# A change to a kernel

A Trainium2 kernel in raw Bass for eight cores. Each change is traced through the code before it is run; then its result is given, and at the end why.

## The inputs

From the reference program:

~~~python
D_MODEL = 2048
BATCH = 8
SEQ = 2048
DEPTH = 1
MEM_LEN = 256
NORM_EPS = 1e-6
MIX_WIDTH = D_MODEL
POOL_WIDTH = MIX_WIDTH // 2
POOL_WINDOWS = (2, 4, 8, 16)
POOL_GROUP = POOL_WIDTH // len(POOL_WINDOWS)
RWKV_WIDTH = MIX_WIDTH - POOL_WIDTH
RWKV_HEAD = 64
RWKV_HEADS = RWKV_WIDTH // RWKV_HEAD
GN_EPS = 64e-5
DECAY_LORA = max(32, int(round(1.8 * RWKV_WIDTH ** 0.5 / 32)) * 32)
AAA_LORA = max(32, int(round(1.8 * RWKV_WIDTH ** 0.5 / 32)) * 32)
GATE_LORA = max(32, int(round(0.6 * RWKV_WIDTH ** 0.8 / 32)) * 32)
SHIFT_COLS = 3 * RWKV_WIDTH + DECAY_LORA + AAA_LORA + GATE_LORA
IN_COLS = POOL_WIDTH + SHIFT_COLS
XATTN_HEADS = 4
XATTN_HEAD_DIM = D_MODEL // XATTN_HEADS
MOE_GROUPS = 4
MOE_EXPERTS_PER_GROUP = 4
MOE_EXPERTS = MOE_GROUPS * MOE_EXPERTS_PER_GROUP
MOE_TOPK = 2
MOE_FF = D_MODEL // 4
kernel_name = "hybrid_pool_rwkv7_memxattn_hmoe"
def setup_inputs(seed: int = 0) -> dict:
    key = jax.random.key(seed)
    ks = iter(jax.random.split(key, 40))
    f32 = jnp.float32
    L, D, C = DEPTH, D_MODEL, RWKV_WIDTH
    def nrm(shape, scale):
        return jax.random.normal(next(ks), shape, f32) * scale
    def gain(shape, base=1.0):
        return base + 0.02 * jax.random.normal(next(ks), shape, f32)
    def unif(shape, lo, hi):
        return jax.random.uniform(next(ks), shape, f32, lo, hi)
    return {
        'x': nrm((BATCH, SEQ, D), 1.0),
        'mem': nrm((BATCH, MEM_LEN, D), 1.0),
        'norm_mix_g': gain((L, D)),
        'w_in': nrm((L, D, IN_COLS), D ** -0.5),
        'pool_w': nrm((L, len(POOL_WINDOWS), POOL_GROUP, POOL_GROUP), POOL_GROUP ** -0.5),
        'pool_scale': gain((L, POOL_WIDTH)),
        'rwkv_mu': unif((L, SHIFT_COLS), 0.0, 1.0),
        'rwkv_w0': unif((L, C), -6.5, -1.5),
        'rwkv_w2': nrm((L, DECAY_LORA, C), 0.5 * DECAY_LORA ** -0.5),
        'rwkv_a0': nrm((L, C), 0.1),
        'rwkv_a2': nrm((L, AAA_LORA, C), AAA_LORA ** -0.5),
        'rwkv_g2': nrm((L, GATE_LORA, C), GATE_LORA ** -0.5),
        'rwkv_k_k': gain((L, C), 0.85),
        'rwkv_k_a': gain((L, C)),
        'rwkv_r_k': nrm((L, RWKV_HEADS, RWKV_HEAD), 0.1),
        'rwkv_ln_w': gain((L, C)),
        'rwkv_ln_b': nrm((L, C), 0.02),
        'w_out': nrm((L, MIX_WIDTH, D), MIX_WIDTH ** -0.5),
        'norm_xattn_g': gain((L, D)),
        'norm_mem_g': gain((L, D)),
        'xattn_w_q': nrm((L, D, D), D ** -0.5),
        'xattn_w_kv': nrm((L, D, 2 * D), D ** -0.5),
        'xattn_w_o': nrm((L, D, D), D ** -0.5),
        'norm_ffn_g': gain((L, D)),
        'moe_w_group': nrm((L, D, MOE_GROUPS), D ** -0.5),
        'moe_b_group': nrm((L, MOE_GROUPS), 0.01),
        'moe_w_expert': nrm((L, D, MOE_EXPERTS), D ** -0.5),
        'moe_b_expert': nrm((L, MOE_EXPERTS), 0.01),
        'moe_w_gate': nrm((L, MOE_EXPERTS, D, MOE_FF), D ** -0.5),
        'moe_w_up': nrm((L, MOE_EXPERTS, D, MOE_FF), D ** -0.5),
        'moe_w_down': nrm((L, MOE_EXPERTS, MOE_FF, D), MOE_FF ** -0.5),
        'norm_final_g': gain((D,)),
    }
~~~

## The kernel

This version passes the check below. Parts that the changes do not touch are left out, as marked.

~~~python
import heapq
import numpy as np
import concourse.bass as bass
import concourse.mybir as mybir
from concourse.bass_utils import run_bass_kernel_spmd
from contextlib import ExitStack
F32 = mybir.dt.float32
BF16 = mybir.dt.bfloat16
I32 = mybir.dt.int32
AF = mybir.ActivationFunctionType
ALU = mybir.AluOpType
AX = mybir.AxisListType
IOA = bass.IndirectOffsetOnAxis
D = 2048
KC = 16
T = 2048
NTT = T // 128
CDEC = float(np.exp(-0.5))
WORDS = 53140
# ... lines 20 to 28 left out
class Buf:
    __slots__ = ("a", "w", "r", "p", "ps")
    def __init__(self, a=None):
        self.a, self.w, self.r, self.p = a, None, [], []
        self.ps = a is not None and a.space == "PSUM"
    def users(self):
        return ([self.w] if self.w is not None else []) + self.r + self.p
    def fresh(self):
        self.r = self.users()
        self.w, self.p = None, []
        return self
class Ring:
    def __init__(self, bufs):
        self.b, self.i = bufs, 0
    def next(self):
        b = self.b[self.i % len(self.b)]
        self.i += 1
        return b.fresh()
# ... lines 47 to 51 left out
class Sched:
    ENG = ("pe", "act", "dve", "pool", "sp")
    def __init__(self, nc, es, pre="", nslots=None):
# ... lines 55 to 57 left out
        self.sem = {e: es.enter_context(nc.semaphore(pre + "s_" + e)) for e in self.ENG}
        self.slots = {e: [es.enter_context(nc.semaphore(f"{pre}d_{e}{i}")) for i in range(n)] for e, n in nslots.items()}
        self.ops = []
        self.regions = []
    def op(self, eng, fn, dur, R=(), W=(), P=(), tbl=None, nbytes=0, after=(), bias=0.0, mode=None):
# ... lines 63 to 65 left out
        pr = set(after)
# ... lines 67 to 88 left out
    def mm(self, items, R=(), W=(), P=(), **kw):
# ... lines 90 to 115 left out
    def act(self, out, in_, func, R=(), W=(), P=(), **kw):
        n = fsz(in_)
        dur = (192 + 0.758 * n) if in_.space == "PSUM" else (203 + 0.833 * n)
        for v in kw.values():
            if not isinstance(v, float):
                dur += 60
        return self.op("act", lambda e: e.activation(out=out, in_=in_, func=func, **kw), dur, R, W, P, tbl=TBL.get(func))
    def tt(self, out, a, b, op, R=(), W=(), P=(), eng="dve"):
        n = fsz(out)
        ps = "PSUM" in (a.space, b.space)
        fast = out.dtype == BF16 and a.dtype == BF16 and b.dtype == BF16
        dur = self._dve(n, ps, fast) * (1.6 if eng == "pool" else 1)
        return self.op(eng, lambda e: e.tensor_tensor(out=out, in0=a, in1=b, op=op), dur, R, W, P)
    def stt(self, out, a, s, b, op0, op1, R=(), W=(), P=(), eng="dve"):
        n = fsz(out)
        dur = self._dve(n, "PSUM" in (a.space, b.space), False) * (1.6 if eng == "pool" else 1)
        return self.op(eng, lambda e: e.scalar_tensor_tensor(out=out, in0=a, scalar=s, in1=b, op0=op0, op1=op1), dur, R, W, P)
    def ts(self, out, a, s1, op0, s2=None, op1=None, R=(), W=(), P=(), eng="dve"):
        n = fsz(out)
        dur = (146 + 1.06 * n) if a.space == "PSUM" else 60 + 0.92 * n
        dur *= 1.6 if eng == "pool" else 1
        kw = dict(out=out, in0=a, scalar1=s1, scalar2=s2, op0=op0)
        if op1 is not None:
            kw["op1"] = op1
        return self.op(eng, lambda e: e.tensor_scalar(**kw), dur, R, W, P)
    def cp(self, out, a, R=(), W=(), P=(), eng="dve"):
        n = fsz(out)
        if eng == "act":
            return self.act(out, a, AF.Copy, R, W, P)
        dur = (146 + 1.06 * n) if a.space == "PSUM" else 60 + 0.6 * n
        return self.op(eng, lambda e: e.tensor_copy(out=out, in_=a), dur, R, W, P)
    def red(self, out, a, op, R=(), W=(), P=()):
        return self.op("dve", lambda e: e.tensor_reduce(out=out, in_=a, axis=AX.X, op=op), 60 + 1.23 * fsz(a), R, W, P)
    def memset(self, out, v, W=(), P=(), eng="dve"):
        return self.op(eng, lambda e: e.memset(out, v), 60 + 0.5 * fsz(out), (), W, P)
    def dma(self, eng, out, in_, R=(), W=(), P=(), **kw):
        n = 1
        for s in out.shape:
            n *= s
        nb = n * (4 if F32 in (out.dtype, in_.dtype) else 2)
        extra = {k: kw.pop(k) for k in list(kw) if k not in ("after", "bias")}
        return self.op(eng, lambda e: e.dma_start(out=out, in_=in_, **extra), 550.0 if eng == "pool" else 60.0, R, W, P, nbytes=nb, **kw)
    def alloc(self, off, n):
        b = Buf()
        for s, e, o in self.regions:
            if s < off + n and off < e:
                b.r += o.users()
        self.regions.append((off, off + n, b))
        return b
    def alias(self, b, subs):
        s, e = next((s, e) for s, e, o in self.regions if o is b)
        for x in subs:
            x.r = b.users()
            self.regions.append((s, e, x))
# ... lines 170 to 249 left out
    def emit(self):
# ... lines 251 to 256 left out
        for o in order:
# ... lines 258 to 278 left out
            for _, s, v, ck in toks:
                if kn.get(id(s), 0) >= v:
                    continue
                waits.append((s, v))
# ... lines 283 to 297 left out
        self.final = [(self.sem[e], cnt[e]) for e in self.ENG if cnt[e]] + [(s, v) for s, v, _ in slot_n.values()]
# ... lines 299 to 305 left out
class Al:
    def __init__(self, S, big, start, end):
        self.S, self.big, self.top, self.end = S, big, start, end
    def _b(self, w):
        b = self.S.alloc(self.top, w)
        a = self.big[:, self.top:self.top + w]
        self.top += w
        assert self.top <= self.end, (self.top, self.end)
        return b, a
    def f32(self, n):
        b, a = self._b(n)
        b.a = a
        return b
    def bf16(self, n):
        b, a = self._b((n + 1) // 2)
        b.a = a.bitcast(BF16)[:, 0:n]
        return b
    def f32s(self, k, n):
        return Ring([self.f32(n) for _ in range(k)])
    def bf16s(self, k, n):
        return Ring([self.bf16(n) for _ in range(k)])
# ... lines 327 to 333 stand in the diff
NCST = 932
QT = 512
HS = [slice(0, 64), slice(64, 128)]
def bc(ap, shape, dim):
    return ap.unsqueeze(dim).to_broadcast(shape)
def build(stop=99, fallback=True):
    nc = bass.Bass("TRN2", target_bir_lowering=False)
    def din(name, shape):
        return nc.dram_tensor(name, list(shape), F32, kind="ExternalInput").ap()
    def dint(name, shape, dt=BF16):
        return nc.dram_tensor(name, list(shape), dt, kind="Internal").ap()
    x = din("x", [T, D])
    mem = din("mem", [256, D])
    w_rkv = din("w_rkv", [24, 128, 2048])
    w_pl = din("w_pl", [8, 128, 2048])
# ... lines 349 to 354 left out
    w_qT = din("w_qT", [D, D])
    w_kv = din("w_kv", [32, 128, 2048])
    w_o = din("w_o", [D, D])
    w_r = din("w_r", [128, 16 * 20])
    b_r = din("b_r", [1, 20])
    wg_l = din("wg_l", [16, 4, 128, 2048])
# ... lines 361 to 367 stand in the diff
    out = nc.dram_tensor("out", [T, D], F32, kind="ExternalOutput").ap()
# ... lines 369 to 377 stand in the diff
        S = Sched(nc, es)
# ... lines 379 to 385 stand in the diff
        mSI, mL = al.bf16(128), al.bf16(64)
# ... lines 387 to 393 stand in the diff
        idx.a, flgi.a = idx.a.bitcast(I32), flgi.a.bitcast(I32)
        sst2 = al.f32s(3, 8)
# ... lines 396 to 414 left out
        S.memset(onesb.a, 1.0, W=[onesb])
# ... lines 416 to 424 left out
        def pvc(name, j=0):
            c = PV[name] + j
# ... lines 427 to 459 stand in the diff
        def rstd_from(st):
            S.act(st.a[:, 1:2], st.a[:, 0:1], AF.Ln, R=[st, pv], P=[st], scale=1.0 / D, bias=pvc("epsn"))
            return S.act(st.a[:, 2:3], st.a[:, 1:2], AF.Exp, R=[st], P=[st], scale=-0.5)
        def evac(dst, ps, R, W=(), P=()):
            tog[0] += 1
            if tog[0] % 2:
                return S.act(dst, ps, AF.Copy, R=R, W=W, P=P)
# ... lines 467 to 495 stand in the diff
        Wp = m.bf16s(2, 1024)
        Np = m.bf16s(2, QT)
        Zr, Sb = m.f32s(2, 64), m.bf16s(4, 64)
        bonr = m.f32s(2, QT)
# ... lines 500 to 565 stand in the diff
                lo = 2 * sh - 1
                S.tt(dst.a[:, lo:16 + QT], src.a[:, lo:16 + QT], src.a[:, lo - sh:16 + QT - sh], ALU.add, R=[src], W=[dst])
                src, sh, n = dst, sh * 2, n + 1
# ... lines 569 to 575 left out
            if cc == 1:
                pw3 = r3(st_["pw"].a, 2)
                for db in range(2):
# ... lines 579 to 581 left out
                    mx = mixr.next()
                    S.act(mx.a, b.a, AF.Copy, R=[b, pv], W=[mx], scale=pvc("pool_scale", gi * 2 + db))
# ... lines 584 to 611 stand in the diff
            S.op("dve", lambda e: e.tensor_tensor_scan(out=tC.a, data0=rmask.a, data1=tS.a, initial=0.0, op0=ALU.mult, op1=ALU.add), 1260.0,
                 R=[rmask, tS], W=[tC])
# ... lines 614 to 620 left out
            S.act(tP.a, tC.a, AF.Exp, R=[tC], W=[tP], scale=CDEC)
            n3 = r3(tN.a, 8)
# ... lines 623 to 629 stand in the diff
            S.tt(B3[:, :, 0:64], r3(tA.a, 8), r3(tP.a, 8), ALU.mult, R=[tA, tP], P=[BK])
            S.tt(B3[:, :, 64:128], r3(tX.a, 8), r3(tP.a, 8), ALU.mult, R=[tX, tP], P=[BK])
# ... lines 632 to 640 left out
        def quad(dst, lf, rf, n, st=True, sp_=True, cr=range(8)):
            return [(dst(h, c), lf(h, c), rf(h, c), st, sp_) for c in cr for h in range(2)]
        def st_solve(u):
            U = units[u]
            AR, BK, vb = U["AR"], U["BK"], U["vb"]
            A3, B3, V3 = r3(AR.a, 8), r3(BK.a, 8), r3(vb.a, 8)
            NB, KB = NBr.next(), KBr.next()
# ... lines 648 to 672 left out
            V_3, K3, T3 = r3(tr[0].a, 8), r3(KB.a, 8), None
# ... lines 674 to 696 left out
            S.mm(quad(lambda h, c: P8[HS[h], c, 0:64], lambda h, c: NB3[HS[h], c, 0:64], lambda h, c: TB3[HS[h], c, :], 64) +
                 quad(lambda h, c: P8[HS[h], c, 64:128], lambda h, c: NB3[HS[h], c, 0:64], lambda h, c: NB3[HS[h], c, 64:128], 64), R=[NB, tr[1]], W=[pair])
# ... lines 699 to 713 stand in the diff
                cza = bkc.a[:, 64 * (c + 1) % 512:64 * (c + 1) % 512 + 64]
                it = [(cza[HS[h], :], B3[HS[h], c, :], K3[HS[h], c, 0:64], True, False) for h in range(2)]
                it += [(cza[HS[h], :], C3[HS[h], c, :], V3[HS[h], c, :], False, Sp is None) for h in range(2)]
# ... lines 717 to 723 stand in the diff
                    S.stt(Z.a, chain["Z"].a, chain["G"][0], cza, ALU.mult, ALU.add, R=[chain["Z"], chain["G"][1], bkc], W=[Z])
                it = []
                for h in range(2):
# ... lines 727 to 729 left out
                    it.append((y, K3[HS[h], c, 0:64], N3[HS[h], c, 64:128], Sp is None, False))
                    it.append((y, V3[HS[h], c, :], K3[HS[h], c, 64:128], False, True))
# ... lines 732 to 744 stand in the diff
            S.act(ysq.a, b.a, AF.Ln, R=[b, pv], W=[ysq], scale=1.0 / 64, bias=pvc("epsg"))
            S.act(ysq.a, ysq.a, AF.Exp, R=[ysq], W=[ysq], scale=-0.5)
# ... lines 747 to 760 stand in the diff
                if 2 <= u:
                    st_chain(u - 2)
                    st_y(u - 2)
                if 1 <= u <= 32:
                    st_solve(u - 1)
# ... lines 766 to 850 stand in the diff
            h2T = d_.f32(16 * 128)
            wrg = d_.f32(16 * 32)
# ... lines 853 to 877 left out
            def routing(bt, lgb, rsb):
# ... lines 879 to 942 left out
                for j in range(4):
                    o_ = b.a[:, j * 24:(j + 1) * 24]
# ... lines 945 to 962 left out
            def recast(o):
                nj[0] += 1
                while (nj[1] - len(ejobs)) * 120 < nj[0] * nj[1] and ejobs:
                    d_, s_, bs = ejobs.pop(0)
                    S.dma("pool", d_, s_, P=[bs], after=[o])
            for tt in range(NTT):
                rows = slice(tt * 128, (tt + 1) * 128)
                (hbb, hq), st = hbs[tt % 3], sst.next()
# ... lines 971 to 981 stand in the diff
                for db in range(4):
                    b = dps.next()
                    ds_ = slice(db * 512, (db + 1) * 512)
# ... lines 985 to 993 left out
                hT3 = r3(hT.a, 16)
                transposes([xb.a[:, k * 128:(k + 1) * 128] for k in range(16)], hT3, [xb], P=[hT], ring=dps)
# ... lines 996 to 1002 stand in the diff
                              accum_out=st.a[:, 4 + h:5 + h])
                S.op("dve", lambda e, st=st: e.reciprocal(out=st.a[:, 8:12], in_=st.a[:, 4:8]), 100.0, R=[st], P=[st])
                for h in range(4):
                    S.ts(Eb.a[:, h * 256:(h + 1) * 256], E32.a[:, h * 256:(h + 1) * 256], st.a[:, 8 + h:9 + h], ALU.mult, R=[E32, st], P=[Eb])
                ET3 = r3(ET.a, 8)
                transposes([Eb.a[:, k * 128:(k + 1) * 128] for k in range(8)], ET3, [Eb], P=[ET], ring=dps)
# ... lines 1009 to 1015 stand in the diff
                S.act(jka, hb, AF.Square, R=hq, W=[E32], P=[st], accum_out=st.a[:, 12:13])
                S.act(st.a[:, 13:14], st.a[:, 12:13], AF.Ln, R=[st, pv], P=[st], scale=1.0 / D, bias=pvc("epsn"))
# ... lines 1018 to 1036 left out
        if stop >= 5:
# ... lines 1038 to 1043 left out
            S.ts(idf.a, tb[:, :, 1], -1e6, ALU.mult, 1e6, ALU.add, R=[tab], W=[idf])
            S.tt(idf.a, idf.a, tb[:, :, 0], ALU.add, R=[idf, tab], W=[idf])
            S.cp(idx.a, idf.a, R=[idf], W=[idx])
# ... lines 1047 to 1062 stand in the diff
            eps_ = Ring(bank)
            outd = [Buf() for _ in range(24)]
            bk, XE = {}, {}
# ... lines 1066 to 1068 left out
            def gather(b):
# ... lines 1070 to 1077 left out
                dst = []
# ... lines 1079 to 1098 left out
            def finish_bucket(b):
                y, yq, ei = bk[b]
                st = sst2.next()
# ... lines 1102 to 1109 left out
            for e in range(16):
                bs = members(e)
# ... lines 1112 to 1117 left out
                for ffc in range(4):
                    pg, pu = eps_.next(), eps_.next()
                    for k, pp in ((0, pg), (1, pu)):
                        w = piece(k, e, ffc)
                        w3 = r3(w.a, 16)
# ... lines 1123 to 1127 left out
                for db in range(4):
                    w = piece(2, e, db)
                    w3 = r3(w.a, 4)
                    ds_ = slice(db * 512, (db + 1) * 512)
                    for j, b in enumerate(bs):
                        y, yq, _ = bk[b]
# ... lines 1134 to 1147 left out
        if stop >= 5 and fallback:
            fv = nc.values_load(flgi.a[0:1, 0:1], min_val=0, max_val=1, skip_runtime_bounds_check_because="a comparison gives 0 or 1")
            with nc.If(fv > 0):
                with nc.Fori(0, NTT) as it:
# ... lines 1152 to 1154 left out
                    y, xn, XT, gt, hid, sb = f_.f32(D), f_.bf16(D), f_.bf16(D), f_.f32(16), f_.bf16(512), f_.bf16(128)
# ... lines 1156 to 1170 left out
                    for e in range(16):
                        ws = []
# ... lines 1173 to 1177 left out
                        for f in range(4):
                            fs = slice(f * 128, (f + 1) * 128)
                            bs = [bank2.next(), bank2.next()]
# ... lines 1181 to 1185 left out
                        for db in range(4):
                            b = bank2.next()
                            ds_ = slice(db * 512, (db + 1) * 512)
# ... lines 1189 to 1205 left out
def host_consts(inp):
# ... lines 1207 to 1209 left out
    def col(v, n):
        return np.ascontiguousarray(np.asarray(v, f).reshape(n, 128).T)
    mu = np.asarray(inp["rwkv_mu"][0], f)
    for k, src, n in (("pool_scale", "pool_scale", 8), ("w0", "rwkv_w0", 8), ("a0", "rwkv_a0", 8), ("k_k", "rwkv_k_k", 8), ("k_a", "rwkv_k_a", 8),
                      ("ln_w", "rwkv_ln_w", 8), ("ln_b", "rwkv_ln_b", 8), ("r_k", "rwkv_r_k", 8)):
# ... lines 1215 to 1230 left out
    tt = np.arange(16)
    for gi, w in enumerate((2, 4, 8, 16)):
# ... lines 1233 to 1237 left out
    for c in range(20):
        cst[c::32, 912 + c] = 1.0
    rm = np.ones((128, QT), f)
# ... lines 1241 to 1247 stand in the diff
    f = np.float32
    w_in = np.asarray(inp["w_in"][0], f)
    def blocks(w):
        n = w.shape[1] // 128
        return w.reshape(16, 128, n, 128).transpose(2, 1, 0, 3).reshape(n, 128, 2048)
    shared = dict(
        w_pl=blocks(w_in[:, 0:1024]), w_rkv=blocks(w_in[:, 1024:4096]), w_lo=w_in[:, 4096:4384].reshape(16, 128, 288).transpose(1, 0, 2).reshape(128, 16 * 288),
# ... lines 1255 to 1267 left out
def kernel(**inputs):
    inp = {k: np.asarray(v) for k, v in inputs.items()}
# ... lines 1270 to 1273 left out
~~~

## The check

Each version is built for the chip and then run in the instruction-level simulator with its race detector on. The run must end, and the outputs must be finite and agree with the reference within bounds. A version can fail by a data race, a semaphore race, a deadlock, NaN or inf, wrong values, a read of memory that it has not written, or a refusal by the build. The simulator fills memory that was never written with NaN and refuses most reads of bytes that still belong to an earlier tile. The race detector takes semaphore waits and drains, with what follows from them, as order. Queue order serves between TensorE's matmuls and transposes, except in the row-tile case below; on another engine it does not order a compute instruction's write after an earlier compute instruction's read, whatever the distance. It also counts as data races, when nothing orders them, two engines on one PSUM bank and 32-partition quadrant, reads included; two matmuls from different row tiles of one tiling mode into one bank and quadrant; and two Pool instructions in which different Q7 cores both read or both write the same 16 partitions, the cores being counted from each operand's start partition. A wait on an engine's compute instruction covers its earlier compute instructions. Most reads of SBUF or PSUM bytes last written under another tensor's name are refused, padding included.

## Change 1, to the kernel above

~~~diff
--- before.py
+++ after.py
@@ -327,7 +327,7 @@
 def r3(ap, a):
     return ap.rearrange("p (a b) -> p a b", a=a)
 PV = dict(pool_scale=0, mu_rkv=8, mu_lo=32, w0=35, a0=43, k_k=51, k_a=59, ln_w=67, ln_b=75, r_k=83, nmu=91, nw0=118, na0=126, omka=134, one=142, tiny=143, epsg=144, epsn=145, cneg=146)
-EXM = 24
+EXM, ERC = 12, 40
 NPV = 91
 NPVT = 148
 CST = dict(ident=0, blk1=128, mSI=256, mL=384, i64=448, cent=512, rcnt=576, LT=640, iota=768, iop=896, i20=900, sm4=912)
@@ -361,7 +361,7 @@
     wu_l = din("wu_l", [16, 4, 128, 2048])
     wd_l = din("wd_l", [16, 4, 128, 2048])
     gB = din("gB", [4, 128, D])
-    gcol = din("gcol", [128, 32])
+    gcol = din("gcol", [128, 64])
     pvd = din("pv", [128, NPV])
     cst = din("cst", [128, NCST])
     rmask_d = din("rmask", [128, QT])
@@ -369,9 +369,8 @@
     mixd = dint("mixd", [4, 128, 16, QT])
     h2_s = dint("h2_s", [T, D], F32)
     gat_s = dint("gat_s", [T, 16], F32)
-    kvc = dint("kvc", [32, 128, 2048])
-    wqc = dint("wqc", [16, 128, 2048])
-    woc = dint("woc", [16, 128, 2048])
+    qkd = dint("qkd", [128, 4, 16, 256])
+    vod = dint("vod", [128, 8, D])
     wec = [dint(n, [16, 4, 128, 2048]) for n in ("wgc", "wuc", "wdc")]
     wel = (wg_l, wu_l, wd_l)
     with ExitStack() as es:
@@ -379,7 +378,7 @@
         big = es.enter_context(nc.sbuf_tensor("big", [128, WORDS], F32))[:]
         psum = es.enter_context(nc.psum_tensor("ps", [128, 4096], F32))[:]
         bank = [Buf(psum[:, i * 512:(i + 1) * 512]) for i in range(8)]
-        CONST_W = 1480
+        CONST_W = 1512
         al = Al(S, big, 0, CONST_W)
         identf, blk1 = al.f32(128), al.f32(128)
         identb, i64b, cent = al.bf16(128), al.bf16(64), al.bf16(64)
@@ -387,7 +386,7 @@
         rmask = al.bf16(QT)
         rcnt = al.f32(64)
         pv = al.f32(NPVT)
-        gc = al.f32(32)
+        gc = al.f32(64)
         LTb, onesb = al.bf16(128), al.bf16(128)
         iota, iop, i20, sm4 = al.f32(128), al.f32(1), al.f32(4), al.f32(20)
         run, tab, idf, idx, flg, flgi = al.f32(24), al.f32(120), al.f32(24), al.f32(24), al.f32(1), al.f32(1)
@@ -427,33 +426,37 @@
             return pv.a[:, c:c + 1]
         m = Al(S, big, CONST_W, WORDS)
         HN_OFF = m.top
-        hn_all = m.bf16(16 * T)
-        hnT = r3(hn_all.a, 16)
-        hnq = [Buf() for _ in range(4)]
-        wring = m.bf16s(5, 2048)
-        pring = m.bf16s(2, 2048)
+        hnr = m.bf16s(2, 16 * QT)
+        AC_OFF = m.top
+        xt1, xn1 = m.f32(D), m.bf16(D)
+        memT = m.bf16(16 * 256)
+        KVr = m.bf16s(2, 4 * 256)
+        cw = m.bf16s(6, 1024)
+        stg = m.bf16s(2, 512)
+        WR_OFF = m.top
+        wring = m.bf16s(6, 2048)
+        pwr = m.bf16s(2, 512)
         qsh = [m.f32(513) for _ in range(3)]
         zr = [m.f32s(2, QT) for _ in range(3)]
         pb_ = [m.f32(16 + QT) for _ in range(2)]
         pta, ptb = m.f32(16 + QT), m.f32(16 + QT)
         pooled = m.bf16s(2, QT)
-        pwr = m.bf16s(2, 512)
-        CFREE = m.top
-        lo1, sg1, sg2 = m.bf16(T), m.bf16(T), m.bf16(T)
+        lo1r, sg1r, sg2r = m.bf16s(2, QT), m.bf16s(2, QT), m.bf16s(2, QT)
         lw, lv, g2a, g2b = m.bf16(1024), m.bf16(1024), m.bf16(1024), m.bf16(1024)
-        lo1q, sg1q, sg2q = [[Buf() for _ in range(4)] for _ in range(3)]
-        for b_, subs in ((hn_all, hnq), (lo1, lo1q), (sg1, sg1q), (sg2, sg2q)):
-            S.alias(b_, subs)
+        shb, pbb = m.f32(32), m.f32(128)
+        shq, pbq = [Buf() for _ in range(27)], [Buf() for _ in range(8)]
+        S.alias(shb, shq)
+        S.alias(pbb, pbq)
+        sts = m.f32s(4, 8)
         W_OFF = m.top
         a_ = Al(S, big, W_OFF, WORDS)
-        gBt = a_.f32(D)
-        xts = a_.f32s(2, D)
-        xns = a_.bf16s(2, D)
-        junk = a_.bf16(D)
-        sts = a_.f32s(4, 8)
-        S.dma("sp", gBt.a, gB[0], W=[gBt])
-        psr = Ring(bank)
+        first = [(a_.f32(D), a_.bf16(D)) for _ in range(3)]
         tog = [0]
+        pair = Buf(psum[:, 0:1024])
+        pair.r = bank[0].users() + bank[1].users()
+        s1 = bank[2].fresh()
+        pr = Ring(bank[3:7])
+        bky = bank[7].fresh()
         def rstd_of(src, srcbuf, st, jk):
             S.act(jk.a, src, AF.Square, R=[srcbuf], W=[jk], P=[st], accum_out=st.a[:, 0:1])
             return rstd_from(st)
@@ -467,29 +470,45 @@
             return S.cp(dst, ps, R=R, W=W, P=P)
         def transposes(srcs, dst3, R, W=(), P=(), ring=None):
             for q in range(len(srcs) // 4):
-                b = (ring or psr).next()
+                b = (ring or pr).next()
                 S.mm([(b.a[:, j * 128:(j + 1) * 128], srcs[q * 4 + j], identb.a, True, True) for j in range(4)], R=R + [identb], W=[b])
                 evac(dst3[:, q * 4:q * 4 + 4], r3(b.a, 4), R=[b], W=W, P=P)
-        for i in range(NTT):
-            xt, xn, st = xts.next(), xns.next(), sts.next()
-            S.dma("sp", xt.a, x[i * 128:(i + 1) * 128, :], W=[xt])
-            rstd_of(xt.a, xt, st, junk)
-            S.stt(xn.a, xt.a, st.a[:, 2:3], gBt.a, ALU.mult, ALU.mult, R=[xt, st, gBt], W=[xn])
-            transposes([xn.a[:, k * 128:(k + 1) * 128] for k in range(16)], hnT[:, :, i * 128:(i + 1) * 128], [xn], P=[hnq[i // 4]])
+        def norm_tile(src, xt, xn, g0, dst3, dbuf):
+            xt.fresh(), xn.fresh()
+            st = sts.next()
+            S.dma("sp", xt.a, src, W=[xt])
+            rstd_of(xt.a, xt, st, xn)
+            S.act(xn.a, xt.a, AF.Copy, R=[xt, st], W=[xn], scale=st.a[:, 2:3])
+            for q in range(4):
+                b = pr.next()
+                S.mm([(b.a[:, j * 128:(j + 1) * 128], xn.a[:, (q * 4 + j) * 128:(q * 4 + j + 1) * 128], identb.a, True, True) for j in range(4)], R=[xn, identb], W=[b])
+                S.tt(dst3[:, q * 4:q * 4 + 4], r3(b.a, 4), bc(gc.a[:, g0 + q * 4:g0 + q * 4 + 4], [128, 4, 128], 2), ALU.mult, R=[b, gc], P=[dbuf])
+        hn = {}
+        def st_norm(i):
+            q = i // 4
+            if i % 4 == 0:
+                hn[q] = hnr.next()
+            xt, xn = first[i] if i < 3 else (xt1, xn1)
+            norm_tile(x[i * 128:(i + 1) * 128, :], xt, xn, 32, r3(hn[q].a, 16)[:, :, (i % 4) * 128:(i % 4 + 1) * 128], hn[q])
         S.memset(lw.a[64:128, :], 0.0, P=[lw])
         S.memset(lv.a[0:64, :], 0.0, P=[lv])
         S.memset(g2b.a, 0.0, W=[g2b])
-        for q in range(4):
-            S.memset(sg2.a[:, q * QT:(q + 1) * QT], 0.0, W=[sg2q[q]])
+        for b_ in sg2r.b:
+            S.memset(b_.a, 0.0, W=[b_])
+        S.memset(shb.a, 0.0, W=shq)
+        S.memset(pbb.a, 0.0, W=pbq)
         S.dma("pool", lw.a[0:64, :], w2, P=[lw])
         S.dma("pool", lv.a[64:128, :], a2, P=[lv])
         S.dma("pool", g2a.a, g2[0:128, :], W=[g2a])
         S.dma("pool", g2b.a[0:32, :], g2[128:160, :], R=[g2b], W=[g2b])
+        for i in range(4):
+            st_norm(i)
         tS, tA, tC, tP, tN, tK, tX, tQ = [m.f32(QT) if i != 4 else m.f32(8 * 65) for i in range(8)]
         ARr = m.bf16s(3, 1024)
         BKr = m.bf16s(2, 1024)
         vbr = m.bf16s(2, QT)
-        GLr = m.f32s(4, 8)
+        GLr = [m.f32s(2, 8) for _ in range(8)]
+        Zc, Sc = [m.f32(64) for _ in range(8)], [m.bf16(64) for _ in range(8)]
         NBr, KBr = m.bf16s(2, 1024), m.bf16s(2, 1024)
         TVr, TBr, TKr = [m.bf16s(2, QT) for _ in range(3)]
         TTr = m.bf16s(1, QT)
@@ -500,66 +519,60 @@
         ysq = m.f32(QT)
         mixr = m.bf16s(3, QT)
         M_TOP = m.top
-        pair = Buf(psum[:, 0:1024])
-        pair.r = bank[0].users() + bank[1].users()
-        s1 = bank[2].fresh()
-        pr = Ring(bank[3:7])
-        bky = bank[7].fresh()
         def proj(wb, wap, n, tq):
             b = pr.next()
+            hnT = r3(hn[tq].a, 16)
             for g in range(4):
-                S.mm([(b.a[0:n, :], wap[:, kc, 0:n], hnT[:, kc, tq * QT:(tq + 1) * QT], kc == 0, kc == 15) for kc in range(4 * g, 4 * g + 4)],
-                     R=[wb, hnq[tq]], W=[b] if g == 0 else (), P=[b] if g else ())
+                S.mm([(b.a[0:n, :], wap[:, kc, 0:n], hnT[:, kc, :], kc == 0, kc == 15) for kc in range(4 * g, 4 * g + 4)],
+                     R=[wb, hn[tq]], W=[b] if g == 0 else (), P=[b] if g else ())
             return b
-        def shifted(b, n, typ, tq, mu, nmu, z):
+        def shifted(b, n, typ, j, mu, nmu, z):
             q = qsh[typ]
-            if tq == 0:
-                S.memset(q.a[0:n, 0:1], 0.0, W=[q])
-            else:
-                S.cp(q.a[0:n, 0:1], q.a[0:n, QT:QT + 1], R=[q], W=[q])
+            c = shb.a[0:n, j:j + 1]
+            S.cp(q.a[0:n, 0:1], c, R=[shq[j]], W=[q])
             S.act(q.a[0:n, 1:QT + 1], b.a[0:n, :], AF.Copy, R=[b, pv], P=[q], scale=mu)
             S.stt(z.a[0:n, :], b.a[0:n, :], nmu, q.a[0:n, 0:QT], ALU.mult, ALU.add, R=[b, q, pv], W=[z])
-        def wload(ring, src):
-            w = ring.next()
+            S.cp(c, q.a[0:n, QT:QT + 1], R=[q], W=[shq[j]])
+        def wload(src):
+            w = wring.next()
             S.dma("pool", w.a, src, W=[w])
             return w
-        lo_w = [wring.next() for _ in range(3)]
         wl3 = w_lo.rearrange("p (k n) -> p k n", k=16)
-        for w_, (c0, n) in zip(lo_w, ((0, 128), (128, 128), (256, 32))):
-            S.dma("pool", r3(w_.a, 16)[:, :, 0:n], wl3[:, :, c0:c0 + n], W=[w_])
-        for tq in range(4):
-            ts_ = slice(tq * QT, (tq + 1) * QT)
-            for bi, n in enumerate((128, 128, 32)):
-                b = proj(lo_w[bi], r3(lo_w[bi].a, 16), n, tq)
+        lo1q, sg1q, sg2q = {}, {}, {}
+        def st_lora(tq):
+            lo1q[tq], sg1q[tq], sg2q[tq] = lo1r.next(), sg1r.next(), sg2r.b[tq % 2]
+            lo1, sg1, sg2 = lo1q[tq], sg1q[tq], sg2q[tq]
+            for bi, (c0, n) in enumerate(((0, 128), (128, 128), (256, 32))):
+                w_ = wring.next()
+                S.dma("pool", r3(w_.a, 16)[:, :, 0:n], wl3[:, :, c0:c0 + n], W=[w_])
+                b = proj(w_, r3(w_.a, 16), n, tq)
                 z = zr[bi].next()
-                shifted(b, n, bi, tq, pv.a[0:n, PV["mu_lo"] + bi:PV["mu_lo"] + bi + 1], pv.a[0:n, PV["nmu"] + 24 + bi:PV["nmu"] + 25 + bi], z)
+                shifted(b, n, bi, 24 + bi, pv.a[0:n, PV["mu_lo"] + bi:PV["mu_lo"] + bi + 1], pv.a[0:n, PV["nmu"] + 24 + bi:PV["nmu"] + 25 + bi], z)
                 if bi == 0:
-                    S.act(lo1.a[64:128, ts_], z.a[64:128, :], AF.Copy, R=[z], P=[lo1q[tq]])
+                    S.act(lo1.a[64:128, :], z.a[64:128, :], AF.Copy, R=[z], P=[lo1])
                     S.act(z.a[0:64, :], z.a[0:64, :], AF.Exp, R=[z], W=[z], scale=-2.0)
                     S.act(z.a[0:64, :], z.a[0:64, :], AF.Ln, R=[z, pv], W=[z], bias=pvc("one")[0:64])
                     S.act(z.a[0:64, :], z.a[0:64, :], AF.Exp, R=[z], W=[z], scale=-1.0)
-                    S.ts(lo1.a[0:64, ts_], z.a[0:64, :], 2.0, ALU.mult, -1.0, ALU.add, R=[z], P=[lo1q[tq]])
+                    S.ts(lo1.a[0:64, :], z.a[0:64, :], 2.0, ALU.mult, -1.0, ALU.add, R=[z], P=[lo1])
                 else:
-                    dst, dq = ((sg1, sg1q), (sg2, sg2q))[bi - 1]
+                    dst = (sg1, sg2)[bi - 1]
                     S.act(z.a[0:n, :], z.a[0:n, :], AF.Exp, R=[z], W=[z], scale=-1.0)
                     S.act(z.a[0:n, :], z.a[0:n, :], AF.Ln, R=[z, pv], W=[z], bias=pvc("one")[0:n])
-                    S.act(dst.a[0:n, ts_], z.a[0:n, :], AF.Exp, R=[z], P=[dq[tq]], scale=-1.0)
+                    S.act(dst.a[0:n, :], z.a[0:n, :], AF.Exp, R=[z], W=[dst], scale=-1.0)
         def pool_piece(k, st_):
-            gi, r = divmod(k, 8)
-            tq, cc = divmod(r, 2)
+            tq, r = divmod(k, 8)
+            gi, cc = divmod(r, 2)
             w = (2, 4, 8, 16)[gi]
-            if r == 0:
-                st_["w"] = [wload(pring, w_pl[gi * 2 + c]) for c in range(2)]
+            if cc == 0:
                 st_["pw"] = pwr.next()
                 S.dma("pool", r3(st_["pw"].a, 2), pool_w[gi].rearrange("(c p) d -> p c d", p=128), W=[st_["pw"]])
-            wb = st_["w"][cc]
+            wb = wload(w_pl[r])
             b = proj(wb, r3(wb.a, 16), 128, tq)
             p = pb_[cc]
-            if tq == 0:
-                S.memset(p.a[:, 0:16], 0.0, W=[p])
-            else:
-                S.cp(p.a[:, 0:16], p.a[:, QT:QT + 16], R=[p], W=[p])
+            pc = pbb.a[:, r * 16:(r + 1) * 16]
+            S.cp(p.a[:, 0:16], pc, R=[pbq[r]], W=[p])
             S.act(p.a[:, 16:16 + QT], b.a, AF.Copy, R=[b], P=[p])
+            S.cp(pc, p.a[:, QT:QT + 16], R=[p], W=[pbq[r]])
             src, sh, n = p, 1, 0
             while sh < w:
                 dst = (pta, ptb)[n % 2]
@@ -584,28 +597,25 @@
                     S.dma("sp", mixd[tq][:, gi * 2 + db, :], mx.a, R=[mx], P=[mixq[tq]])
         mixq = [Buf() for _ in range(4)]
         pst = {}
-        units = [dict(hp=u // 4, q=u % 4) for u in range(32)]
+        units = [dict(hp=u % 8, q=u // 8) for u in range(32)]
         marks = []
         def st_proj(u):
             U = units[u]
             hp, q = U["hp"], U["q"]
-            if q == 0:
-                U["w"] = [wload(wring, w_rkv[t * 8 + hp]) for t in (1, 0, 2)]
-            else:
-                U["w"] = units[u - 1]["w"]
+            U["w"] = [wload(w_rkv[t * 8 + hp]) for t in (1, 0, 2)]
             for i, t in enumerate((1, 0, 2)):
                 b = proj(U["w"][i], r3(U["w"][i].a, 16), 128, q)
                 z = zr[t].next()
-                shifted(b, 128, t, q, pvc("mu_rkv", t * 8 + hp), pvc("nmu", t * 8 + hp), z)
+                shifted(b, 128, t, t * 8 + hp, pvc("mu_rkv", t * 8 + hp), pvc("nmu", t * 8 + hp), z)
                 U["rkv"[t]] = z
         def st_prep(u):
             U = units[u]
             hp, q = U["hp"], U["q"]
-            cs, tsl = slice(hp * 128, (hp + 1) * 128), slice(q * QT, (q + 1) * QT)
+            cs = slice(hp * 128, (hp + 1) * 128)
             k, r, v = U["k"], U["r"], U["v"]
             for t, lx, bias in ((tS, lw, "nw0"), (tA, lv, "na0")):
                 b = pr.next()
-                S.mm([(b.a, lx.a[:, cs], lo1.a[:, tsl], True, True)], R=[lx, lo1q[q]], W=[b])
+                S.mm([(b.a, lx.a[:, cs], lo1q[q].a, True, True)], R=[lx, lo1q[q]], W=[b])
                 S.act(t.a, b.a, AF.Exp, R=[b, pv], W=[t], scale=-1.0, bias=pvc(bias, hp))
                 S.act(t.a, t.a, AF.Ln, R=[t, pv], W=[t], bias=pvc("one"))
                 S.act(t.a, t.a, AF.Exp, R=[t], W=[t], scale=-1.0)
@@ -623,7 +633,7 @@
             S.act(n3[:, :, 1:65], r3(tC.a, 8), AF.Exp, R=[tC], P=[tN], scale=-CDEC)
             S.tt(tX.a, tX.a, k.a, ALU.mult, R=[tX, k], W=[tX])
             S.tt(tA.a, tA.a, tK.a, ALU.mult, R=[tA, tK], W=[tA])
-            AR, BK, vb, GL = ARr.next(), BKr.next(), vbr.next(), GLr.next()
+            AR, BK, vb, GL = ARr.next(), BKr.next(), vbr.next(), GLr[hp].next()
             U.update(AR=AR, BK=BK, vb=vb, GL=GL)
             A3, B3 = r3(AR.a, 8), r3(BK.a, 8)
             S.stt(A3[:, :, 0:64], r3(tK.a, 8), -1.0, n3[:, :, 0:64], ALU.mult, ALU.mult, R=[tK, tN], P=[AR])
@@ -699,15 +709,14 @@
             S.act(A3[:, :, 0:64], P8[:, :, 0:64], AF.Copy, R=[pair], P=[AR])
             S.tt(A3[:, :, 64:128], P8[:, :, 64:128], A3[:, :, 64:128], ALU.add, R=[pair, AR], P=[AR])
             U.update(NB=NB, KB=KB, TV=tr[0], TB=tr[1], TK=tr[2])
-        chain = dict(S=None, Z=None, G=None)
+        chains = [dict(S=None, Z=None, G=None) for _ in range(8)]
         def st_chain(u):
             U = units[u]
             A3, N3, K3, V3, B3, C3 = [r3(U[n].a, 8) for n in ("AR", "NB", "KB", "TV", "TB", "TK")]
             AR, NB, KB, TV, TB, TK, GL = [U[n] for n in ("AR", "NB", "KB", "TV", "TB", "TK", "GL")]
             Y3 = r3(bky.a, 8)
             bky.fresh()
-            if U["q"] == 0:
-                chain.update(S=None, Z=None, G=None)
+            hp, chain = U["hp"], chains[U["hp"]]
             for c in range(8):
                 Sp = chain["S"]
                 bkc = bky if c < 7 else pr.next()
@@ -717,7 +726,7 @@
                 if Sp is not None:
                     it += [(cza[HS[h], :], A3[HS[h], c, 0:64], Sp.a[HS[h], :], False, True) for h in range(2)]
                 S.mm(it, R=[KB, TV, TB, TK, AR] + ([Sp] if Sp else []), P=[bkc])
-                Z = Zr.next()
+                Z = Zr.next() if c < 7 else Zc[hp].fresh()
                 if Sp is None:
                     S.cp(Z.a, cza, R=[bkc], W=[Z])
                 else:
@@ -732,13 +741,13 @@
                 it = [it[i] for i in ((0, 3, 1, 4, 2, 5) if Sp is not None else (0, 2, 1, 3))]
                 S.mm(it, R=[AR, NB, KB, TV] + ([Sp] if Sp else []), P=[bky])
                 marks.append(S.ops[-1])
-                Sn = Sb.next()
+                Sn = Sb.next() if c < 7 else Sc[hp].fresh()
                 S.act(Sn.a, Z.a, AF.Copy, R=[Z, GL], W=[Sn], scale=GL.a[:, c:c + 1])
                 chain.update(S=Sn, Z=Z, G=(GL.a[:, c:c + 1], GL))
         def st_y(u):
             U = units[u]
             hp, q = U["hp"], U["q"]
-            cs, tsl = slice(hp * 128, (hp + 1) * 128), slice(q * QT, (q + 1) * QT)
+            cs = slice(hp * 128, (hp + 1) * 128)
             S.act(ysq.a, bky.a, AF.Square, R=[bky], W=[ysq])
             b = pr.next()
             S.mm([(b.a, blk1.a, ysq.a, True, True)], R=[blk1, ysq], W=[b])
@@ -747,14 +756,73 @@
             S.tt(ysq.a, bky.a, ysq.a, ALU.mult, R=[bky, ysq], W=[ysq])
             S.stt(ysq.a, ysq.a, pvc("ln_w", hp), U["bon"].a, ALU.mult, ALU.add, R=[ysq, U["bon"], pv], W=[ysq])
             b = pr.next()
-            S.mm([(b.a, g2a.a[:, cs], sg1.a[:, tsl], True, False), (b.a, g2b.a[:, cs], sg2.a[:, tsl], False, True)],
+            S.mm([(b.a, g2a.a[:, cs], sg1q[q].a, True, False), (b.a, g2b.a[:, cs], sg2q[q].a, False, True)],
                  R=[g2a, g2b, sg1q[q], sg2q[q]], W=[b])
             mx = mixr.next()
             S.stt(mx.a, ysq.a, pvc("ln_b", hp), b.a, ALU.add, ALU.mult, R=[ysq, b, pv], W=[mx])
             S.dma("sp", mixd[q][:, 8 + hp, :], mx.a, R=[mx], P=[mixq[q]])
         n3 = r3(tN.a, 8)
         S.memset(n3[:, :, 0:1], 1.0, P=[tN])
+        wed = [[[Buf() for _ in range(4)] for _ in range(16)] for _ in range(3)]
+        ejobs = [(wec[k][e][c], wel[k][e][c], wed[k][e][c]) for e in range(16) for k in range(3) for c in range(4)][:ERC * 4]
+        qkq, voq = [Buf() for _ in range(4)], [Buf() for _ in range(4)]
+        mT3 = r3(memT.a, 16)
+        def cpiece(src):
+            w = cw.next()
+            S.dma("pool", w.a, src, W=[w])
+            return w
+        def spill(b, dst, dq, gain=None):
+            s_ = stg.next()
+            if gain is None:
+                evac(s_.a, b.a, R=[b], W=[s_])
+            else:
+                S.tt(r3(s_.a, 2), r3(b.a, 2), bc(gain, [128, 2, 256], 2), ALU.mult, R=[b, gc], W=[s_])
+            S.dma("sp", dst, s_.a if gain is None else r3(s_.a, 2), R=[s_], P=[dq])
+        def c_steps():
+            for i in range(2):
+                norm_tile(mem[i * 128:(i + 1) * 128, :], xt1, xn1, 48, mT3[:, :, i * 128:(i + 1) * 128], memT)
+                yield
+            for h in range(4):
+                kv = []
+                for t in range(2):
+                    KV = KVr.next()
+                    kv.append(KV)
+                    for jp in range(2):
+                        b = pr.next()
+                        for i in range(2):
+                            for g in range(2):
+                                w = cpiece(w_kv[t * 16 + h * 4 + jp * 2 + i][:, g * 1024:(g + 1) * 1024])
+                                w3 = r3(w.a, 8)
+                                S.mm([(b.a[:, i * 256:(i + 1) * 256], w3[:, k, :], mT3[:, g * 8 + k, :], g + k == 0, g * 8 + k == 15) for k in range(8)],
+                                     R=[w, memT], P=[b])
+                        evac(r3(KV.a, 4)[:, jp * 2:jp * 2 + 2, :], r3(b.a, 2), R=[b], P=[KV])
+                        yield
+                K3, V3 = r3(kv[0].a, 4), r3(kv[1].a, 4)
+                for half in range(2):
+                    ws = [cpiece(w_qT[(h * 4 + i) * 128:(h * 4 + i + 1) * 128, half * 1024:(half + 1) * 1024]) for i in range(4)]
+                    for cp_ in range(0, 8, 2):
+                        b = pr.next()
+                        for c in (cp_, cp_ + 1):
+                            o_ = b.a[:, (c - cp_) * 256:(c - cp_ + 1) * 256]
+                            S.mm([(o_, ws[i].a[:, c * 128:(c + 1) * 128], K3[:, i, :], i == 0, i == 3) for i in range(4)], R=ws + [kv[0]], P=[b])
+                        c = half * 8 + cp_
+                        spill(b, qkd[:, h, c:c + 2, :], qkq[h], gc.a[:, c:c + 2])
+                        yield
+                for half in range(2):
+                    ws = [cpiece(w_o[(h * 4 + i) * 128:(h * 4 + i + 1) * 128, half * 1024:(half + 1) * 1024]) for i in range(4)]
+                    for mc in range(2):
+                        for db in range(2):
+                            b = pr.next()
+                            S.mm([(b.a, V3[:, i, mc * 128:(mc + 1) * 128], ws[i].a[:, db * 512:(db + 1) * 512], i == 0, i == 3) for i in range(4)],
+                                 R=ws + [kv[1]], W=[b])
+                            d0 = half * 1024 + db * 512
+                            spill(b, vod[:, h * 2 + mc, d0:d0 + 512], voq[h])
+                            yield
         if stop >= 2:
+            st_lora(0)
+            cg = c_steps()
+            NS = 82
+            done = 0
             for u in range(32 + 2):
                 if u < 32:
                     st_proj(u)
@@ -766,85 +834,42 @@
                 if u < 32:
                     pool_piece(u, pst)
                     st_prep(u)
-        kvd, wqd, wod = [[Buf() for _ in range(n)] for n in (32, 16, 16)]
-        wed = [[[Buf() for _ in range(4)] for _ in range(16)] for _ in range(3)]
-        jobs = [(kvc[j], w_kv[j], kvd[j]) for j in range(32)]
-        jobs += [(wqc[j], w_qT[j * 128:(j + 1) * 128, :], wqd[j]) for j in range(16)]
-        jobs += [(woc[j], w_o[j * 128:(j + 1) * 128, :], wod[j]) for j in range(16)]
-        ejobs = [(wec[k][e][c], wel[k][e][c], wed[k][e][c]) for e in range(16) for k in range(3) for c in range(4)]
-        jobs += ejobs[:EXM * 4]
+                    q, r = divmod(u, 8)
+                    if q < 3:
+                        if r in (2, 3, 4, 5):
+                            st_norm((q + 1) * 4 + r - 2)
+                        elif r == 6:
+                            st_lora(q + 1)
+                    if stop >= 3:
+                        while done < NS and done * 31 < NS * u:
+                            next(cg, None)
+                            done += 1
+        for ji, (d_, s_, bs) in enumerate(ejobs[:EXM * 4]):
+            S.dma("pool", d_, s_, P=[bs], after=[marks[ji * 232 // (EXM * 4)]])
         ejobs = ejobs[EXM * 4:]
-        for ji, (d_, s_, bs) in enumerate(jobs):
-            S.dma("pool", d_, s_, P=[bs], after=[marks[ji * 232 // len(jobs)]])
-        if stop >= 3:
-            c_ = Al(S, big, HN_OFF, HN_OFF + 16384)
-            QK, VO = c_.bf16(16 * 1024), c_.bf16(8 * D)
-            QK3, VO3 = r3(QK.a, 16), r3(VO.a, 8)
-            c_ = Al(S, big, HN_OFF + 16384, CFREE)
-            KVT, memT = c_.bf16(32 * 256), c_.bf16(16 * 256)
-            KV3, mT3 = r3(KVT.a, 32), r3(memT.a, 16)
-            cw = c_.bf16s(7, 2048)
-            mst = c_.f32s(2, 8)
-            cps = Ring(bank[3:6])
-            cm = Al(S, big, HN_OFF, HN_OFF + 8192)
-            mx_, mg, mn_ = cm.f32(D), cm.f32(D), cm.bf16(D)
-            mj = cm.bf16(D)
-            S.dma("sp", mg.a, gB[1], W=[mg])
-            for i in range(2):
-                mx_.fresh(), mn_.fresh()
-                st = mst.next()
-                S.dma("sp", mx_.a, mem[i * 128:(i + 1) * 128, :], W=[mx_])
-                rstd_of(mx_.a, mx_, st, mj)
-                S.stt(mn_.a, mx_.a, st.a[:, 2:3], mg.a, ALU.mult, ALU.mult, R=[mx_, st, mg], W=[mn_])
-                transposes([mn_.a[:, k * 128:(k + 1) * 128] for k in range(16)], mT3[:, :, i * 128:(i + 1) * 128], [mn_], P=[memT], ring=cps)
-            for o_ in (QK, VO):
-                for b_ in (mx_, mg, mn_, mj):
-                    o_.r += b_.users()
-            def cload(src, dep):
-                w = cw.next()
-                S.dma("sp", w.a, src, R=[dep], W=[w])
-                return w
-            for j in range(0, 32, 2):
-                b = cps.next()
-                for i in range(2):
-                    w = cload(kvc[j + i], kvd[j + i])
-                    w3 = r3(w.a, 16)
-                    for g in range(2):
-                        S.mm([(b.a[:, i * 256:(i + 1) * 256], w3[:, kc, :], mT3[:, kc, :], kc == 0, kc == 15) for kc in range(8 * g, 8 * g + 8)],
-                             R=[w, memT], P=[b])
-                evac(KV3[:, j:j + 2, :], r3(b.a, 2), R=[b], P=[KVT])
+        if stop >= 4:
+            QK, VO = Al(S, big, HN_OFF, HN_OFF + 8192).bf16(16 * 1024), Al(S, big, AC_OFF, AC_OFF + 8192).bf16(8 * D)
+            QKh, VOh = [[Buf() for _ in range(4)] for _ in range(2)]
+            S.alias(QK, QKh)
+            S.alias(VO, VOh)
+            QK4, VO3 = QK.a.rearrange("p (h c m) -> p h c m", h=4, c=16), r3(VO.a, 8)
+            wo_ = Al(S, big, WR_OFF, WR_OFF + 16384).bf16(16 * D)
+            wok = [Buf() for _ in range(16)]
+            for i in range(16):
+                b_ = S.alloc(WR_OFF + i * 1024, 1024)
+                wok[i].r = b_.users()
+                S.regions.append((WR_OFF + i * 1024, WR_OFF + (i + 1) * 1024, wok[i]))
+            wo3 = r3(wo_.a, 16)
             for h in range(4):
-                ws = [cload(wqc[h * 4 + i], wqd[h * 4 + i]) for i in range(4)]
-                for cp_ in range(0, 16, 2):
-                    b = cps.next()
-                    tog[0] += 1
-                    for c in (cp_, cp_ + 1):
-                        o_ = b.a[:, (c - cp_) * 256:(c - cp_ + 1) * 256]
-                        S.mm([(o_, ws[i].a[:, c * 128:(c + 1) * 128], KV3[:, h * 4 + i, :], i == 0, i == 3) for i in range(4)], R=ws + [KVT], P=[b])
-                    for c in (cp_, cp_ + 1):
-                        o_ = b.a[:, (c - cp_) * 256:(c - cp_ + 1) * 256]
-                        if tog[0] % 2:
-                            S.act(QK3[:, c, h * 256:(h + 1) * 256], o_, AF.Copy, R=[b, gc], P=[QK], scale=gc.a[:, c:c + 1])
-                        else:
-                            S.ts(QK3[:, c, h * 256:(h + 1) * 256], o_, gc.a[:, c:c + 1], ALU.mult, R=[b, gc], P=[QK])
+                S.dma("sp", VO3[:, 2 * h:2 * h + 2, :], vod[:, 2 * h:2 * h + 2, :], R=[voq[h]], W=[VOh[h]])
             for h in range(4):
-                ws = [cload(woc[h * 4 + i], wod[h * 4 + i]) for i in range(4)]
-                for mc in range(2):
-                    for db in range(4):
-                        b = cps.next()
-                        S.mm([(b.a, KV3[:, 16 + h * 4 + i, mc * 128:(mc + 1) * 128], ws[i].a[:, db * 512:(db + 1) * 512], i == 0, i == 3) for i in range(4)],
-                             R=ws + [KVT], W=[b])
-                        evac(VO3[:, h * 2 + mc, db * 512:(db + 1) * 512], b.a, R=[b], P=[VO])
-        if stop >= 4:
-            wo_ = Al(S, big, WORDS - 16384, WORDS).bf16(16 * D)
-            wok = [Buf() for _ in range(16)]
-            S.alias(wo_, wok)
-            wo3 = r3(wo_.a, 16)
-            d_ = Al(S, big, HN_OFF + 16384, WORDS - 16384)
+                S.dma("sp", QK4[:, h], qkd[:, h], R=[qkq[h]], W=[QKh[h]])
+            d2 = Al(S, big, AC_OFF + 8192, WR_OFF)
+            d_ = Al(S, big, WR_OFF + 16384, WORDS)
+            mxr = Ring([d2.bf16(16 * 128), d_.bf16(16 * 128)])
             hbs = [(d_.f32(D), [Buf() for _ in range(4)]) for _ in range(3)]
             for b_, subs in hbs:
                 S.alias(b_, subs)
-            mxr = d_.bf16s(2, 16 * 256)
             xb, hT = d_.bf16(D), d_.bf16(D)
             E32, Eb, ET = d_.f32(1024), d_.bf16(1024), d_.bf16(1024)
             jka = E32.a.bitcast(BF16)
@@ -971,11 +996,10 @@
                 hb = hbb.a
                 for b_ in hq:
                     b_.fresh()
-                if tt % 2 == 0:
-                    mxb = mxr.next()
-                    q_, o_ = divmod(tt * 128, QT)
-                    S.dma("sp", r3(mxb.a, 16), mixd[q_][:, :, o_:o_ + 256], R=[mixq[q_]], W=[mxb])
-                m3 = r3(mxb.a, 16)[:, :, (tt % 2) * 128:(tt % 2) * 128 + 128]
+                mxb = mxr.next()
+                q_, o_ = divmod(tt * 128, QT)
+                S.dma("sp", r3(mxb.a, 16), mixd[q_][:, :, o_:o_ + 128], R=[mixq[q_]], W=[mxb])
+                m3 = r3(mxb.a, 16)
                 S.dma("sp", hb, x[rows, :], W=hq)
                 if tt % 4 == 0:
                     lgb, rsb = LG.next(), rsd.next()
@@ -996,7 +1020,7 @@
                 E32.fresh(), Eb.fresh(), ET.fresh()
                 for half in range(2):
                     b = dps.next()
-                    S.mm([(b.a, hT3[:, kc, :], QK3[:, kc, half * 512:(half + 1) * 512], kc == 0, kc == 15) for kc in range(16)], R=[hT, QK], W=[b])
+                    S.mm([(b.a, hT3[:, kc, :], QK4[:, half * 2:half * 2 + 2, kc, :], kc == 0, kc == 15) for kc in range(16)], R=[hT] + QKh[half * 2:half * 2 + 2], W=[b])
                     for i in range(2):
                         h = half * 2 + i
                         S.act(E32.a[:, h * 256:(h + 1) * 256], b.a[:, i * 256:(i + 1) * 256], AF.Exp, R=[b, st], P=[E32, st], scale=st.a[:, 2:3],
@@ -1009,7 +1033,7 @@
                 for db in range(4):
                     b = dps.next()
                     ds_ = slice(db * 512, (db + 1) * 512)
-                    S.mm([(b.a, ET3[:, k, :], VO3[:, k, ds_], k == 0, k == 7) for k in range(8)], R=[ET, VO], W=[b])
+                    S.mm([(b.a, ET3[:, k, :], VO3[:, k, ds_], k == 0, k == 7) for k in range(8)], R=[ET] + VOh, W=[b])
                     S.tt(hb[:, ds_], b.a, hb[:, ds_], ALU.add, R=[b, hq[db]], W=[hq[db]])
                     recast(S.ops[-1])
                 S.dma("sp", h2_s[rows, :], hb, R=hq, W=[h2d[tt]])
@@ -1047,16 +1071,17 @@
             S.red(flg.a, run.a, ALU.max, R=[run], W=[flg])
             S.ts(flg.a, flg.a, 128.0, ALU.is_gt, R=[flg], W=[flg])
             S.cp(flgi.a, flg.a, R=[flg], W=[flgi])
-            wx = Al(S, big, WORDS - 16384, WORDS)
+            wx = Al(S, big, WR_OFF, WR_OFF + 16384)
             wxr = Ring([wx.bf16(2048) for _ in range(16)])
-            e_ = Al(S, big, CONST_W, WORDS - 16384)
+            e_ = Al(S, big, HN_OFF, WR_OFF)
             XEr = Ring([e_.bf16(16 * 384) for _ in range(5)])
+            xn = e_.bf16(D)
+            hidr = e_.bf16s(2, 4 * 384)
+            e_ = Al(S, big, WR_OFF + 16384, WORDS)
+            sbr = e_.bf16s(2, 384)
             ys = [(e_.f32(D), [Buf() for _ in range(4)]) for _ in range(6)]
             for b_, subs in ys:
                 S.alias(b_, subs)
-            xn = e_.bf16(D)
-            hidr = e_.bf16s(2, 4 * 384)
-            sbr = e_.bf16s(2, 384)
             jkb = e_.bf16(D)
             gL = e_.f32(D)
             S.dma("sp", gL.a, gB[2], W=[gL])
@@ -1241,7 +1266,7 @@
     rm[:, ::64] = 0.0
     w_r = np.concatenate([inp["moe_w_group"][0], inp["moe_w_expert"][0]], 1).astype(f)
     b_r = np.concatenate([inp["moe_b_group"][0], inp["moe_b_expert"][0]])[None, :].astype(f)
-    gcol = np.concatenate([col(inp["norm_xattn_g"][0], 16), col(inp["norm_ffn_g"][0], 16)], 1)
+    gcol = np.concatenate([col(inp[n][0], 16) for n in ("norm_xattn_g", "norm_ffn_g", "norm_mix_g", "norm_mem_g")], 1)
     return dict(gB=gBh, pv=pvh, cst=cst, rmask=rm, gcol=gcol, w_r=w_r.reshape(16, 128, 20).transpose(1, 0, 2).reshape(128, 320), b_r=b_r)
 def make_in_maps(inp, cores):
     c = host_consts(inp)
~~~

### Trace

1. The diff, hunk by hunk.
 - `EXM` goes from 24 to 12 and `ERC = 40` is new. `gcol` and `gc` grow to 64 columns, and `CONST_W` to 1512.
 - DRAM `kvc`, `wqc`, `woc` go; `qkd` and `vod` come.
 - Normalised x becomes `hnr`, two quarter slots. `xt1, xn1, memT, KVr, cw, stg` are new in the main phase, and `wring` has 6 slots.
 - LoRA outputs become two-slot rings, and carries move to `shb` and `pbb`.
 - `pair, s1, pr, bky` are made earlier, and normalisation uses `pr`.
 - Gains are applied after the transpose.
 - Units run quarter by quarter with eight chains (`Zc, Sc, GLr[hp]`).
 - K, V, QK and VO are computed by the generator `c_steps`, and QK and VO are spilled to DRAM.
 - Phase D reloads them, `QK4` is head-major, and `mxr` holds one tile.
 - The expert phase is laid out again, and `gcol` has four gains.

2. Space in the main phase, in words. `CONST_W` 1512 + `hnr` 8192 gives `AC_OFF` 9704. Then 2048 + 1024 + 2048 + 1024 + 3072 + 512 = 9728 gives `WR_OFF` 19432. `wring` 6144, `pwr` 512, `qsh` 1539, `zr` 3072, `pb_` with `pta/ptb` 2112, `pooled` 512, LoRA rings 1536, `lw..g2b` 2048, carries 160 and `sts` 32 give `W_OFF` 37099. Next come 4104 for `tS..tQ`, then 1536, 1024, 512, `GLr` 128, `Zc/Sc` 768, 2048, 1536, 256, 1024, 512, 256, 1024, `ysq` 512 and `mixr` 768. The top is 53107 words, 212428 bytes, against 53140 words, 212560 bytes. It fits by 132 bytes.

3. Space later. QK takes 8192 words, exactly up to `AC_OFF`; VO takes 8192 of 9728, and the first `mxr` slot takes 1024 of the 1536 left. The expert phase below `WR_OFF` takes 15360 + 1024 + 1536 = 17920, exactly 19432 - 1512. Above 35816 it takes 384 + 12288 + 1024 + 2048 = 15744 of 17324. The printed allocations of `d_` take 13824 of 17324, with more left than before (3500 against 1996). Allocations in left-out lines cannot be summed.

4. Does a later tile overwrite `first`? `first` starts at `W_OFF`, and so does `tS`. The loop `for i in range(4): st_norm(i)` stands before `tS` is allocated, and `alloc` does `b.r += o.users()`. Tiles 0 to 2 use `first`, and every later tile takes `(xt1, xn1)`. The overlap is closed by the users copied at allocation.

5. One `norm_tile`. Square writes junk to `xn` with `W=[xn]`, then Copy rewrites it with `W=[xn]`, so the scheduler is given the dependence. Each quarter of the transpose fills one 512-column bank. The multiply takes PSUM `[128,4,128]` and a broadcast of `gc` to that shape: one PSUM input, on VectorE, output bf16 in SBUF. Gain columns 32 and 48 match the host order (xattn, ffn, mix, mem).

6. Do two `hnr` slots suffice? In quarter q, `st_norm` for q+1 runs at r = 2..5, and its slot was last read by quarter q-1, at u = 8q-1. `st_lora(q+1)` runs at r = 6, after its four tiles. `next()` keeps old users as prerequisites. For q = 3 nothing is added. Four tiles are there before `st_lora(0)`.

7. LoRA rings. `st_y` of quarter q-1 last runs at iteration 8q+1, before `st_lora(q+1)` at 8q+6. `sg2r.b[tq % 2]` has no `fresh`, but its write is `W=[dst]`, which carries earlier readers. Rows 32 to 127 keep the memset zeros, and `g2b` has zeros there too. `lo1` has both halves written as `P` after `next()`.

8. Carries. At q = 0, `shifted` copies column j of `shb`, zeroed by `W=shq`. It later stores `q.a[0:n, QT:QT+1]` with `R=[q]`, after the Copy listed as `P=[q]`. Indices run 0..23 for t*8+hp and 24..26 for LoRA, inside 32. For the pool branch r = 0..7 at 16 columns each fills 128. `w_pl[r]` equals `gi*2+cc`, and `pwr.next()` at cc = 0 serves cc = 1.

9. `zr` has two slots per type, and LoRA now takes one between units. Could unit u's z be lost? `st_lora` follows `st_prep(u)` in the trace, and the printed `st_solve` reads `AR`, `BK`, `vb`, not z. The readers printed in `st_prep` precede it. Closed for the printed readers.

10. Chains. Unit 0 is hp 0, q 0; unit 8 is hp 0, q 1. At c = 7 the state goes to `Zc[hp]` and `Sc[hp]`, which only unit u+8 reads. `GLr[hp]` has two slots: the GL of q is read until c = 0 of q+1, and its slot is retaken in the prep of q+2, after that chain was traced. At c = 7 of q+1, `Zc[hp].fresh()` keeps its reader from c = 0. `marks` has 256 entries; the largest index is 47*232//48 = 227.

11. `c_steps` trips: 2 + 4*(4 + 8 + 8) = 82 yields, equal to `NS`. At u = 0 the condition is 0 < 0; at u = 31 it runs until done = 82. The last yield follows the last `spill`, so every part is traced.

12. Contents. For K, block `t*16+h*4+jp*2+i`, half g, holds 8 pieces of 128 columns and meets `mT3[:, g*8+k]`. Two 256-column groups share a bank. The Trainium skill's page on PSUM says `first_mm` clears bits over the bank but not data. Group i = 0 has finished before i = 1 starts, so neither sum is lost. QK uses four `cw` slots of six, and no other code takes `cw` between yields. The gain multiply sees `[128,2,256]`. VO rows come from `w_o[(h*4+i)*128...]` and columns from `half*1024+db*512`. Casting loads are issued from `pool`, which the skill's DMA page requires.

13. Reload. `spill` marks `P=[qkq[h]]` or `voq[h]`, and the loads have `R=[qkq[h]]` and `R=[voq[h]]`. Heads fill `QK4[:, h]` and `VO3[:, 2h:2h+2]`. The score matmul lists `QKh[half*2:half*2+2]`, and VO readers list all of `VOh`. The moving operand is two runs of 256, 512 columns in all, into a 512-column bank; whether the builder minds the rank difference is not printed, but the count is equal and the pattern legal.

14. `wok[i].r = b_.users()` follows an `alloc` that saw `wo_`, whose `r` covers the whole region. Each `wok` is registered, so `wx` later waits on its users.

15. `ERC` cuts `ejobs` to 160 of 192. Twelve jobs belong to an expert, so experts 0 to 12 and the four gate pieces of expert 13 are cast. Who supplies the other 32 pieces? If `piece` always read `wec`, those bytes would be unwritten. Its body is left out; whether it can load `wel` directly is not visible, so no finding follows.

16. Weighing. No printed line gives a fault. The riskiest new printed access is `VO` and `QK` reloaded over the quarter buffers and C tiles; `alloc` and `R=[voq[h]]`, `R=[qkq[h]]` close it. The remaining doubt is the unseen `piece`, which would mean a read of unwritten DRAM. The forecast is a pass.

Verdict before the run: it passes the check (chance of passing: 75 in 100).

### Result

The version passed the check.

## Why change 1 passed

A near version produced NaN or inf:

~~~text
NonfiniteError: vod has 65536 nan elements, 12.5%
~~~

From that version to this one:

~~~diff
--- before.py
+++ after.py
@@ -842,5 +842,5 @@
                             st_lora(q + 1)
                     if stop >= 3:
-                        while done < NS and done * 31 < NS * (u - 0.5):
+                        while done < NS and done * 31 < NS * u:
                             next(cg, None)
                             done += 1
~~~

The place most easily broken is the pacing of `c_steps`. It is a generator, so anything after the last `next(cg, None)` is never traced and no later line drains it. It yields 2 + 4*(4 + 8 + 8) = 82 times, which equals `NS = 82`. At u = 31, the last trip with u < 32, `done * 31 < NS * u` still holds for done = 81 (2511 < 2542) and stops at 82. The 82nd call traces the last `spill`, at h = 3, half = 1, mc = 1, db = 1.

The near version has `NS * (u - 0.5)`. At u = 31 its bound is 2501, so done = 80 passes (2480) and 81 does not (2511). The 82nd call is missing. That spill would write `vod[:, 7, 1536:2048]`, 128*512 = 65536 elements, exactly the count in the message. The printed 12.5% fits 65536 of 128*2*2048 = 524288, which is likely the head 3 load `vod[:, 2 * h:2 * h + 2, :]` rather than all of `vod`. `R=[voq[h]]` cannot help, because a write that was never traced is no prerequisite. The rule comes from the check: never-written memory holds NaN. The loop bound and the loads come from the code.

On a chip. No chip run of this version is shown, and a pass in the simulator leaves that open.

The trace in hindsight. The forecast was right. Step 11 decided it: 82 yields, done = 82 at u = 31, last yield after the last `spill`. Step 16 ranked the reload over old buffers as riskier and did not return to the pacing.

Step 10 is false in "which only unit u+8 reads". `Zc[hp]` is also read by unit u itself, in `S.act(Sn.a, Z.a, AF.Copy, ...)` at c = 7, and for q = 3 there is no unit u+8. The closure stands.

Step 13 left the rank of the `QK4` operand open; the pass settles it for this build and simulator. Steps 15 and 16 left the 32 uncast pieces open because the body of `piece` is left out; the pass shows that no unwritten `wec` bytes were read in this run. Step 3 could not sum left-out allocations; they fit.

To carry over. When work is moved into a generator paced by a counter in another loop, count its yields and evaluate the pacing condition on the loop's last trip, checking that the final write is traced before the code that reads it.
